# A change to a kernel

A Trainium2 kernel in Tile. Each change is traced through the code before it is run; then its result is given, and at the end why.

## The inputs

From the reference program:

~~~python
D_MODEL = 1024
BATCH = 1
SEQ = 256
DEPTH = 2
HEAD_DIM = 64
ROPE_THETA = 10000.0
SWA_HEADS = 16
SWA_KV_HEADS = 4
SWA_WINDOW = 128
SWA_BLOCK = 128
SWA_Q = SWA_HEADS * HEAD_DIM
SWA_KV = SWA_KV_HEADS * HEAD_DIM
SWA_IN = SWA_Q + 2 * SWA_KV
NSA_HEADS = 16
NSA_KV_HEADS = 4
CMP_LEN = 32
CMP_STRIDE = 16
CMP_HIDDEN = 256
SEL_BLOCK = 64
SEL_TOPN = 16
NSA_WINDOW = 512
NSA_QCHUNK = 32
SEL_FORCE = 1e4
NSA_Q = NSA_HEADS * HEAD_DIM
NSA_KV = NSA_KV_HEADS * HEAD_DIM
NSA_IN = NSA_Q + 6 * NSA_KV + 3 * NSA_HEADS
D_FF = 3584
N_EXPERTS = 8
TOP_K = 2
DN_ALPHA = (2 * DEPTH) ** 0.25
DN_BETA = (8 * DEPTH) ** -0.25
LN_EPS = 1e-5
NEG_INF = -1e30
N_EVEN = (DEPTH + 1) // 2
N_ODD = DEPTH // 2
kernel_name = 'hybrid_swa_sink_nsa_moe_deepnorm'
~~~

The reference program's inputs, by name, type and shape:

~~~text
x: float32 [1, 256, 1024]
a_w_in: float32 [1, 1024, 1536]
a_w_out: float32 [1, 1024, 1024]
a_sinks: float32 [1, 16]
b_w_in: float32 [1, 1024, 2608]
b_w_out: float32 [1, 1024, 1024]
b_cmp_pos_k: float32 [1, 32, 64]
b_cmp_pos_v: float32 [1, 32, 64]
b_cmp_k_w1: float32 [1, 2048, 256]
b_cmp_k_w2: float32 [1, 256, 64]
b_cmp_v_w1: float32 [1, 2048, 256]
b_cmp_v_w2: float32 [1, 256, 64]
ffn_w_gate: float32 [1, 1024, 3584]
ffn_w_up: float32 [1, 1024, 3584]
ffn_w_down: float32 [1, 3584, 1024]
moe_router: float32 [1, 1024, 8]
moe_w_gate: float32 [1, 8, 1024, 3584]
moe_w_up: float32 [1, 8, 1024, 3584]
moe_w_down: float32 [1, 8, 3584, 1024]
ln_gain: float32 [2, 2, 1024]
ln_bias: float32 [2, 2, 1024]
~~~

## The kernel

This version passes the check below. Parts that the changes do not touch are left out, as marked.

~~~python
from contextlib import ExitStack
import numpy as np
import concourse.bass as bass
import concourse.tile as tile
from concourse import mybir
from concourse._compat import with_exitstack
F32 = mybir.dt.float32
# ... lines 8 to 13 stand in the diff
P = 128
S = 256
NT = S // P
D = 1024
KT = D // P
HD = 64
NH = 16
NKV = 4
G = NH // NKV
DFF = 3584
FC = 512
NFC = DFF // FC
NE = 8
CMP_LEN = 32
CMP_STRIDE = 16
NCMP = (S - CMP_LEN) // CMP_STRIDE + 1
CP = 16
CMP_HID = 256
SWA_IN = 1536
NSA_IN = 2608
SCALE = HD ** -0.5
ALPHA = 4 ** 0.25
# ... lines 36 to 44 stand in the diff
    import ml_dtypes
    f32, bf16 = np.float32, ml_dtypes.bfloat16
    inv = f32(1.0) / (f32(10000.0) ** (np.arange(0, HD, 2, dtype=f32) / f32(HD)))
    ang = np.arange(S, dtype=f32)[:, None] * inv[None, :].astype(f32)
    cos, sin = np.cos(ang).astype(f32), np.sin(ang).astype(f32)
    rope = np.stack([np.concatenate([cos, cos], 1), np.concatenate([-sin, sin], 1)], 1)
    rope = np.concatenate([rope, rope * f32(SCALE)], 1)
    i, j = np.arange(P)[:, None], np.arange(P)[None, :]
    tri = np.where(j <= i, 0.0, NEG)
    upper = np.where(j > i, 0.0, NEG)
    masks = np.stack([np.concatenate([tri] * 4, 1),
                      np.concatenate([upper, tri] * 2, 1)], 1)
    eye = np.eye(P)
    before = (i < j) * 1.0
    bf = np.concatenate([eye, before, np.ones((P, P)), masks.reshape(P, -1)], 1)
# ... lines 60 to 66 stand in the diff
@with_exitstack
def trunk(ctx: ExitStack, tc: tile.TileContext, a, out, dbg=None):
    nc = tc.nc
    dbg = dbg or {}
    PE, ACT, DVE, POOL, SP = nc.tensor, nc.scalar, nc.vector, nc.gpsimd, nc.sync
    const = ctx.enter_context(tc.tile_pool(name="const", bufs=1))
    act = ctx.enter_context(tc.tile_pool(name="act", bufs=1))
    wts = ctx.enter_context(tc.tile_pool(name="wts", bufs=1))
    psum = ctx.enter_context(tc.tile_pool(name="psum", bufs=8, space=bass.MemoryType.PSUM))
    def bank(dtype=F32):
        return psum.tile([P, 512], dtype, name="ps", tag="ps")
    cbf = const.tile([P, 3 * P + 2 * 512], BF16, name="cbf")
# ... lines 79 to 88 stand in the diff
    def split(hi, lo, src):
        ACT.activation(hi, src, AF.Copy)
        DVE.tensor_tensor(lo, src, hi.bitcast(F32), op=OP.subtract)
    PART = 2048
    order, raws, ready = [], [], []
    state = {"loaded": 0, "ahead": RAW, "more": None, "there": 0, "grain": 1}
    def new_raw():
        pool, n = state["more"] or (None, 0)
        if state["there"] < n:
            state["there"] += 1
            return pool.tile([P, PART], F32, name="more", tag="more", bufs=n), 1
        return wts.tile([P, PART], F32, name="raw", tag="raw", bufs=RAW), 0
    def plan(src, exact=True, part=PART):
        kt, cols = src.shape[0] // P, src.shape[1]
        n = max(i for i in range(1, part // cols + 1) if kt % i == 0)
        for k0 in range(0, kt, n):
            order.append((src[k0 * P:(k0 + n) * P, :], n, cols, exact))
    def load():
        while state["loaded"] < len(order) and len(raws) < state["ahead"]:
            src, n, cols, exact = order[state["loaded"]]
            state["loaded"] += 1
            raw, there = new_raw()
            raw = raw[:, :n * cols].rearrange("p (k f) -> p k f", k=n)
            SP.dma_start(raw, src.rearrange("(k p) f -> p k f", p=P))
            raws.append((raw, exact, there))
    def feed():
        load()
        raw, exact, there = raws.pop(0)
        state["there"] -= there
        if exact:
            n, cols = raw.shape[1:]
            hi, lo = (wts.tile([P, PART], F32R, name=x, tag=x, bufs=LIVE)[:, :n * cols]
                      .rearrange("p (k f) -> p k f", k=n) for x in ("hi", "lo"))
            step = min(n, state["grain"])
            for k in range(0, n, step):
                split(hi[:, k:k + step, :], lo[:, k:k + step, :], raw[:, k:k + step, :])
            ready.append((hi, lo))
        else:
            ready.append((raw,))
        load()
    def take(count=1, spare=None):
        spare = max(0, LIVE - count) if spare is None else spare
        while (raws or state["loaded"] < len(order)) and len(ready) < count + spare:
            feed()
        parts = ready[:count]
        del ready[:count]
        return parts
    def mm3(ps, lhs, w, first, last):
        (xh, xl), (wh, wl) = lhs, w
        PE.matmul(ps, xh, wh, start=first, stop=False)
        PE.matmul(ps, xh, wl, start=False, stop=False)
        PE.matmul(ps, xl, wh, start=False, stop=last)
    def gemm(ps, T, part, k0, kt, cols=slice(None)):
        wh, wl = part
        for k in range(wh.shape[1]):
            mm3(ps, (T[0][:, k0 + k, :], T[1][:, k0 + k, :]), (wh[:, k, cols], wl[:, k, cols]),
                k0 + k == 0, k0 + k == kt - 1)
    def new_T():
        return tuple(act.tile([P, KT, P], F32R, name=n, tag=n, bufs=2) for n in ("Th", "Tl"))
    def transposed(src):
        T = new_T()
        for h in range(2):
            ps = bank().rearrange("p (k t) -> p k t", k=4)
            for k in range(4):
                PE.transpose(ps[:, k, :], src[:, (4 * h + k) * P:(4 * h + k + 1) * P], ident)
            split(T[0][:, 4 * h:4 * h + 4, :], T[1][:, 4 * h:4 * h + 4, :], ps)
        return T
    class Lazy(dict):
        def __init__(self, make):
            super().__init__()
            self.make = make
        def __missing__(self, t):
            self[t] = self.make(t)
            return self[t]
    def project(Ts, width, outs, whole=0):
        outs.update({t: bank()[:, :width] for t in range(NT)})
        k0 = 0
        if whole:
            Ts[0]
            parts = take(whole)
            for t in range(NT):
                for i, part in enumerate(parts):
                    gemm(outs[t], Ts[t], part, i * KT // whole, KT)
                    yield
        while not whole and k0 < KT:
            part, = take()
            for t in range(NT):
                gemm(outs[t], Ts[t], part, k0, KT)
                yield
            k0 += part[0].shape[1]
    def one(g):
        next(g, None)
        yield
    def after(n, g):
        for _ in range(n):
            yield
        yield from g
    def weave(main, *side):
        for _ in main:
            for g in side:
                next(g, None)
        return side
    def together(*gens):
        gens = list(gens)
        while gens:
            gens = [g for g in gens if next(g, gens) is not gens]
    def together_gen(*gens):
        gens = list(gens)
        while gens:
            gens = [g for g in gens if next(g, gens) is not gens]
            yield
    def run(*gens):
        for g in gens:
            yield from g
    class Norm:
# ... lines 204 to 210 stand in the diff
            self.gain, self.bias = gain, bias
            for dst, src in ((gain, a["ln_gain"]), (bias, a["ln_bias"])):
                ACT.dma_start(dst, src[i, j:j + 1, :].to_broadcast([P, D]))
        def load_raw(self):
            gb = wts.tile([P, PART], F32, name="raw", tag="raw", bufs=RAW)
            self.load(gb[:, :D], gb[:, D:])
# ... lines 217 to 234 stand in the diff
            if t == 1:
                Ts[0]
            self.apply(t)
    def out_half(oTs, norm, Ts):
        ps = [bank() for _ in range(NT)]
        parts = take(2, 1)
        for t in range(NT):
            for i, part in enumerate(parts):
                gemm(ps[t], oTs[t], part, i * KT // 2, KT)
            norm.add(t, 1, ps[t])
            norm.close(t, Ts)
    def keep(name, xs):
        if name in dbg:
            for t in range(NT):
                SP.dma_start(dbg[name][t * P:(t + 1) * P, :], xs[t])
    def rotate(pool, ps, t, n, scaled=0):
        A, B = (pool.tile([P, 8, HD], F32, name="rot", tag="pt", bufs=PT)[:, :n, :] for _ in range(2))
        H = HD // 2
        def tab(k, lo, hi):
            return rope[:, t, 2 * scaled + k, lo:hi].unsqueeze(1).to_broadcast([P, n, hi - lo])
        DVE.tensor_tensor(A, ps, tab(0, 0, HD), op=OP.mult)
        DVE.tensor_tensor(B[:, :, :H], ps[:, :, H:], tab(1, 0, H), op=OP.mult)
        DVE.tensor_tensor(B[:, :, H:], ps[:, :, :H], tab(1, H, HD), op=OP.mult)
        DVE.tensor_tensor(A, A, B, op=OP.add)
        return A
    def four_T(src):
        pb = bank().rearrange("p (k t) -> p k t", k=4)
        for g in range(4):
            PE.transpose(pb[:, g, :], src[:, g].rearrange("p a d -> p (a d)"), ident)
        return pb
    def queries(pool, dst, ps, t, gap=1):
        q = rotate(pool, ps.rearrange("p (h d) -> p h d", d=HD), t, 8, 1)
        qs = pool.tile([P, 8, 2, HD], F32R, name="qs", tag="p", bufs=PB)
        split(qs[:, :, 0, :], qs[:, :, 1, :], q)
        for _ in range(gap):
            yield
        for h in (0, 4):
            ACT.activation(dst[:, h:h + 4, :], four_T(qs[:, h:h + 4].bitcast(F32)), AF.Copy)
    def twice(k):
        return k.unsqueeze(2).to_broadcast([P, NKV, 2, HD])
    def keys(pool, hi, lo, ps, t):
        k = rotate(pool, ps, t, NKV)
        kd = pool.tile([P, 2, NKV, 2, HD], F32R, name="kd", tag="p", bufs=PB)
        split(kd[:, 0], kd[:, 1], twice(k))
        yield
# ... lines 280 to 291 left out
    def out_first(oTs, norm):
        ps, cur = [], []
        def add(j):
            if j == 0:
                ps.extend(bank() for _ in range(NT))
            if j % 4 == 0:
                cur[:] = take(1, 1 + j // 4)
            wh, wl = cur[0]
            for t in range(NT):
                mm3(ps[t], (oTs[t][0][:, j, :], oTs[t][1][:, j, :]), (wh[:, j % 4, :], wl[:, j % 4, :]),
                    j == 0, j == KT - 1)
                if j == KT - 1:
                    norm.add(t, 0, ps[t])
        return add
    def pairs(units, oTs, norm):
        add = out_first(oTs, norm)
# ... lines 308 to 322 left out
    def plan_swiglu(w):
        back = None
        for wg, wu, wd in w:
            for c in range(NFC):
# ... lines 327 to 331 left out
                back = wd[f, :]
# ... lines 333 to 351 left out
    Ts = Lazy(lambda t: transposed(xs[t]))
# ... lines 353 to 363 left out
    with tc.tile_pool(name="swa", bufs=1) as pool:
        PT, PB = 6, 6
# ... lines 366 to 373 left out
        def unit(t, j):
            g, nk = j // 2, (t + 1) * P
            hs = slice(2 * j, 2 * j + 2)
            mx = pool.tile([P, 6, 2], F32, name="mx", bufs=6)
            p = pool.tile([P, 2, S], F32, name="p", tag="p2", bufs=5)[:, :, :nk]
            ps = bank()[:, :2 * nk]
            s = ps.rearrange("p (h k) -> p h k", h=2)
            PE.matmul(ps, identb, (mask_band if t else mask_tri)[:, :2 * nk], start=True, stop=False,
                      skip_group_check=True)
            for i in range(2):
                for part in range(2):
                    PE.matmul(s[:, i, :], qT[t][:, 2 * j + i, :], kT[:, part, g, :nk], start=False,
                              stop=i == 1 and part == 1, skip_group_check=True)
            DVE.tensor_reduce(mx[:, 0, :], s, axis=AX.X, op=OP.max, negate=True)
            DVE.tensor_tensor(mx[:, 1, :], mx[:, 0, :], nsink[:, 1, hs], op=OP.min)
            for i in range(2):
                ACT.activation(p[:, i, :], s[:, i, :], AF.Exp, bias=mx[:, 1, i:i + 1], accum_out=mx[:, 4, i:i + 1])
            yield
            DVE.tensor_tensor(mx[:, 2, :], mx[:, 1, :], nsink[:, 0, hs], op=OP.add)
            ACT.activation(mx[:, 3, :], mx[:, 2, :], AF.Exp)
            DVE.tensor_tensor(mx[:, 5, :], mx[:, 3, :], mx[:, 4, :], op=OP.add)
            DVE.reciprocal(mx[:, 5, :], mx[:, 5, :])
            for i in range(2):
                DVE.tensor_scalar(p[:, i, :], p[:, i, :], mx[:, 5, i:i + 1], None, op0=OP.mult)
            yield
            pb = bank()[:, :2 * nk]
            for k in range(t + 1):
                for i in range(2):
                    n = 2 * k + i
                    PE.transpose(pb[:, n * P:(n + 1) * P], p[:, i, k * P:(k + 1) * P], ident)
            pt = pool.tile([P, 2 * S], F32, name="pt", tag="pt", bufs=PT)[:, :2 * nk]
            ACT.activation(pt, pb, AF.Copy)
            yield
            po = bank()
            for k in range(t + 1):
                for i in range(2):
                    n = 2 * k + i
                    PE.matmul(po[i * HD:(i + 1) * HD, :P], v[:, k, g, :], pt[:, n * P:(n + 1) * P],
                              start=k == 0, stop=k == t, skip_group_check=True)
            split(oTs[t][0][:, j, :], oTs[t][1][:, j, :], po[:, :P])
        ps_kv, ps_q = {}, [{}, {}]
        for _ in project(Ts, 512, ps_kv, 4):
            pass
        together(*weave(project(Ts, 512, ps_q[0]), run(*(keys_values(ps_kv[t], t) for t in range(NT)))))
        oTs = Lazy(lambda t: new_T())
        norm = Norm(xs, 0, 0).load_raw()
        att = pairs(lambda j: [unit(0, j), unit(1, j)], oTs, norm)
# ... lines 421 to 430 stand in the diff
            if whole:
                parts = take(2)
                for t in range(n):
                    for i, part in enumerate(parts):
                        gemm(ps[t], Ts[t], part, i * KT // 2, KT)
            else:
                for i in range(2):
                    part, = take()
                    for t in range(n):
                        gemm(ps[t], Ts[t], part, i * KT // 2, KT)
        def down(c, hTs, ys, last, between=None):
            def add(t, i, part):
                for k in range(2):
                    for o in range(2):
                        mm3(ys[t][o], (hTs[t][0][:, 2 * i + k, :], hTs[t][1][:, 2 * i + k, :]),
                            (part[0][:, k, o * 512:(o + 1) * 512], part[1][:, k, o * 512:(o + 1) * 512]),
                            c == 0 and i + k == 0, c == NFC - 1 and i + k == 2)
            if last is None:
                for i in range(2):
                    part, = take()
                    for t in range(n):
                        add(t, i, part)
                    if i == 0 and between:
                        between()
            else:
                if between:
                    between()
                parts = take(2)
                for t in range(n):
                    for i, part in enumerate(parts):
                        add(t, i, part)
                    last(t, ys[t])
        back = None
        for job, (Ts, follow, last) in enumerate(jobs):
            ys = None
            for c in range(NFC):
                gs = [bank() for _ in range(n)]
                gate_up(gs, Ts, c == 0)
                hs = []
                for t in range(n):
                    h = pool.tile([P, FC], F32, name="h", bufs=n + 1)
                    ACT.activation(h, gs[t], AF.Silu)
                    hs.append(h)
                us = [bank() for _ in range(n)]
                gate_up(us, Ts, False)
                for t in range(n):
                    DVE.tensor_tensor(hs[t], hs[t], us[t], op=OP.mult)
                hTs = []
                def turn():
                    for t in range(n):
                        ps = bank().rearrange("p (k t) -> p k t", k=4)
                        for k in range(4):
                            PE.transpose(ps[:, k, :], hs[t][:, k * P:(k + 1) * P], ident)
                        hT = [pool.tile([P, 4, P], F32R, name=x, tag=x, bufs=hbufs) for x in ("hTh", "hTl")]
                        split(hT[0], hT[1], ps)
                        hTs.append(hT)
                if back:
                    back(turn)
                else:
                    turn()
                if ys is None:
                    ys = [[bank() for _ in range(2)] for _ in range(n)]
                follow(c)
                back = (lambda between=None, c=c, hTs=hTs, ys=ys, last=last:
                        down(c, hTs, ys, last if c == NFC - 1 else None, between))
# ... lines 496 to 510 stand in the diff
        posT = pool.tile([P, 2, CMP_LEN // 2], F32, name="posT")
        posn = pool.tile([CMP_LEN // 2, 2, P], F32, name="posn")
        for k, pos in enumerate(("b_cmp_pos_k", "b_cmp_pos_v")):
            ACT.dma_start(posn[:, k, :], a[pos][0].rearrange("(k s) d -> k (s d)", s=2))
        wk2 = pool.tile([P, 2, 2, HD], F32, name="wk2")
        wv2 = pool.tile([P, 2, HD], F32, name="wv2")
        for e in range(2):
            ACT.dma_start(wk2[:, :, e, :], a["b_cmp_k_w2"][0].rearrange("(k p) d -> p k d", p=P))
        ACT.dma_start(wv2, a["b_cmp_v_w2"][0].rearrange("(k p) d -> p k d", p=P))
        gate = pool.tile([P, NT, NH, 3], F32, name="gate")
        kT = pool.tile([P, 2, NKV, 2, S], F32R, name="kT")
        v = pool.tile([P, NT, 2, NKV, HD], F32, name="v")
        qT = [pool.tile([P, NH, P], F32R, name=f"qT{t}") for t in range(NT)]
        kcc = pool.tile([P, NKV, 2, CP], F32R, name="kcc")
        vcc = pool.tile([P, 2, 4, 2, HD], F32, name="vcc")
        cT = [pool.tile([P, NKV, S], F32, name="cT", tag="p", bufs=PB) for _ in range(2)]
        def blocks_in(ps, t):
            ps = ps.rearrange("p (h d) -> p h d", d=HD)
            ds = []
            for k in range(2):
                src = rotate(pool, ps[:, :NKV, :], t, NKV) if k == 0 else ps[:, NKV:, :]
                d = pool.tile([P, NKV, 2, HD], F32, name="d", tag="pt", bufs=PT)
                ACT.activation(d, twice(src), AF.Copy)
                ds.append(d)
            yield
            for k in range(2):
                (ACT.copy if k else DVE.tensor_copy)(cT[k][:, :, t * P:(t + 1) * P], four_T(ds[k]))
        def compress():
            C = NKV * CP
            pb = bank()
            for k in range(2):
                PE.transpose(pb[:, k * 16:(k + 1) * 16], posn[:, k, :], ident[:16, :16])
            DVE.tensor_copy(posT, pb[:, :32].rearrange("p (a b) -> p a b", a=2))
            hc = bank().rearrange("p (k h) -> p k h", k=2)[:C]
            Xs = []
            for k in range(2):
                X = pool.tile([P, CMP_LEN // 2, NKV, CP], F32, name="X", tag="p", bufs=PB)
                POOL.memset(X[:, CMP_LEN // 4:, :, NCMP:], 0.0)
                for s in range(2):
                    rows = slice(s * HD, (s + 1) * HD)
                    for hf in range(2):
                        n, ls = CP - hf, slice(hf * 8, (hf + 1) * 8)
                        src = cT[k][rows].rearrange("p g (c l) -> p g l c", l=CMP_STRIDE)[:, :, s::2, hf:]
                        DVE.tensor_tensor(
                            X[rows, ls, :, :n].rearrange("p l g c -> p g l c"), src[:, :, :, :n],
# ... lines 556 to 651 left out
        def unit(t, j, heads):
# ... lines 653 to 669 left out
            for i in range(n):
                for br in range(2):
                    ACT.activation(p[:, i, br, :], s[:, i, br, :], AF.Exp, bias=mx[:, 0, i, br:br + 1],
                                   accum_out=mx[:, 1, i, br:br + 1])
            yield
            DVE.reciprocal(mx[:, 2], mx[:, 1])
            DVE.tensor_tensor(mx[:, 2], mx[:, 2], gate[:, t, hs, 1:3], op=OP.mult)
            for i in range(n):
                for br in range(2):
                    DVE.tensor_scalar(p[:, i, br, :], p[:, i, br, :], mx[:, 2, i, br:br + 1], None, op0=OP.mult)
            yield
            steps = [(i, br, k) for k in range(t + 1) for br in range(2) for i in range(n)]
            pb = bank()
            for m, (i, br, k) in enumerate(steps):
                PE.transpose(pb[:, m * P:(m + 1) * P], p[:, i, br, k * P:(k + 1) * P], ident)
            pt = pool.tile([P, 512], F32, name="pt", tag="pt", bufs=PT)
            ACT.activation(pt, pb, AF.Copy)
            yield
            if heads[0] == 0:
                sums[t, j] = bank()[:, :P]
            po = sums[t, j]
            for m, (i, br, k) in enumerate(steps):
                h = heads[i]
                PE.matmul(po[h * HD:(h + 1) * HD, :], v[:, k, br, g, :], pt[:, m * P:(m + 1) * P],
                          start=k + br == 0, stop=False, skip_group_check=True)
            if heads[-1] == 1:
                PE.matmul(po, vcc[:, j // 4, j % 4].rearrange("p e d -> p (e d)"), pcT[:, t, j // 4, :], start=False,
                          stop=True, skip_group_check=True)
                split(oTs[t][0][:, j, :], oTs[t][1][:, j, :], po)
        ps = [{} for _ in range(6)]
        for _ in project(Ts, 512, ps[0], 2):
            pass
        comp = compress()
        together(*weave(project(Ts, 512, ps[1]), run(*(blocks_in(ps[0][t], t) for t in range(NT)), one(comp))))
        together(*weave(project(Ts, 280, ps[2]), run(one(comp), *(selected(ps[1][t], t) for t in range(NT)))))
        next(comp)
        together(*weave(project(Ts, 280, ps[3]), run(*(window(ps[2][t], t) for t in range(NT)))))
        next(comp)
        together(*weave(project(Ts, 512, ps[4]), run(one(comp), *(window_gates(ps[3][t], t) for t in range(NT)), one(comp))))
        oTs = Lazy(lambda t: new_T())
        norm = Norm(xs, 1, 0).load_raw()
        att = pairs(lambda j: [unit(1, j, (0,)), unit(1, j, (1,)), unit(0, j, (0, 1))], oTs, norm)
        rest = weave(project(Ts, 512, ps[5]),
                     run(one(comp), *(queries(pool, qT[t][:, 0:8, :], ps[4][t], t) for t in range(NT))), after(3, att))
        together(compressed(0), *rest,
# ... lines 715 to 772 stand in the diff
    most = moe.tile([P, 1], F32, name="most")
# ... lines 774 to 855 stand in the diff
    for t in range(NT):
        for h in range(2):
            norm.stats(t, h)
        norm.apply(t)
        SP.dma_start(out[0, t * P:(t + 1) * P, :], acc[t])
_INS = ["x", "a_w_in", "a_w_out", "a_sinks", "b_w_in", "b_w_out", "b_cmp_pos_k", "b_cmp_pos_v",
        "b_cmp_k_w1", "b_cmp_k_w2", "b_cmp_v_w1", "b_cmp_v_w2", "ffn_w_gate", "ffn_w_up", "ffn_w_down",
        "moe_router", "moe_w_gate", "moe_w_up", "moe_w_down", "ln_gain", "ln_bias"]
def kernel(**inputs):
    import concourse.bacc as _bacc
    from concourse.bass_utils import run_bass_kernel_spmd as _run
    nc = _bacc.Bacc("TRN2", target_bir_lowering=False, num_devices=1)
    given = {n: np.ascontiguousarray(inputs[n]) for n in _INS}
    given.update(constants())
    arrays, aps = {}, {}
# ... lines 871 to 873 left out
    out = nc.dram_tensor("out_0", (1, S, D), F32, kind="ExternalOutput").ap()
# ... lines 875 to 878 left out
~~~

## The check

Each version is built for the chip and then run in the instruction-level simulator with its race detector on. The run must end, and the outputs must be finite and agree with the reference within bounds. A version can fail by a data race, a semaphore race, a deadlock, NaN or inf, wrong values, a read of memory that it has not written, or a refusal by the build. The simulator fills memory that was never written with NaN and refuses most reads of bytes that still belong to an earlier tile. Tile gives a tile its slot at its first write; tiles of one tag take their slots in the order in which the code first writes them, while other ready work may be reordered; a deadlock over slots is found when the kernel is built.

## Change 1, to the kernel above

~~~diff
--- before.py
+++ after.py
@@ -8,6 +8,7 @@
 F32R = mybir.dt.float32r
 BF16 = mybir.dt.bfloat16
 I32 = mybir.dt.int32
+U32 = mybir.dt.uint32
 AF = mybir.ActivationFunctionType
 OP = mybir.AluOpType
 AX = mybir.AxisListType
@@ -36,9 +37,9 @@
 EPS = 1e-5
 NEG = -1e30
 CAP = 128
-RAW = 5
+RAW = 6
 LIVE = 3
-MORE = 4
+MORE = 6
 LAG = 3
 GRAIN = 8
 def constants():
@@ -60,7 +61,7 @@
     c = np.arange(CP)[None, :]
     seen = ((CMP_STRIDE * c + CMP_LEN - 1 <= np.arange(S)[:, None]) & (c < NCMP)) * 1.0
     cmp_mask = np.stack([np.where(seen > 0, 0.0, NEG), seen], 1)
-    fl = np.concatenate([eye, np.broadcast_to(j, (P, P)), np.broadcast_to(np.arange(NE)[None, :], (P, NE)),
+    fl = np.concatenate([eye, np.broadcast_to(j + 1, (P, P)), np.broadcast_to(np.arange(NE)[None, :], (P, NE)),
                          np.full((P, 1), -0.5), (i // CP == np.arange(8)[None, :]) * 1.0], 1)
     return {"rope": rope.astype(f32), "cbf": bf.astype(bf16), "cf": fl.astype(f32),
             "cmask": cmp_mask.astype(f32)}
@@ -79,10 +80,10 @@
     cf = const.tile([P, 2 * P + NE + 9], F32, name="cf")
     rope = const.tile([P, NT, 4, HD], F32, name="rope")
     cmask = const.tile([P, NT, 2, CP], F32, name="cmask")
-    xs = [act.tile([P, D], F32, name="x", tag="x", bufs=4) for _ in range(NT)]
+    xs = [act.tile([P, D], F32, name=f"x{t}") for t in range(NT)]
     SP.dma_start(cf[:, :P], a["cf"][:, :P])
     SP.dma_start(xs[0], a["x"][0, :P, :])
-    ident, iota, iota8, mhalf, own = (
+    ident, iota1, iota8, mhalf, own = (
         cf[:, :P], cf[:, P:2 * P], cf[:, 2 * P:2 * P + NE], cf[:, 2 * P + NE:2 * P + NE + 1], cf[:, 2 * P + NE + 1:])
     identb, before, ones = cbf[:, :P], cbf[:, P:2 * P], cbf[:, 2 * P:3 * P]
     mask_tri, mask_band = (cbf[:, 3 * P + 512 * k:3 * P + 512 * (k + 1)] for k in range(2))
@@ -204,7 +205,6 @@
         def __init__(self, xs, i, j):
             self.xs = xs
             self.at = i, j
-            self.pre = [act.tile([P, D], F32, name="x", tag="x", bufs=4) for _ in range(NT)]
             self.st = [act.tile([P, 2, 6], F32, name="st", bufs=2) for _ in range(NT)]
         def load(self, gain, bias):
             i, j = self.at
@@ -217,18 +217,21 @@
             return self
         def add(self, t, h, ps):
             s = slice(h * 512, (h + 1) * 512)
-            DVE.scalar_tensor_tensor(self.pre[t][:, s], self.xs[t][:, s], ALPHA, ps, op0=OP.mult, op1=OP.add)
+            DVE.scalar_tensor_tensor(self.xs[t][:, s], self.xs[t][:, s], ALPHA, ps, op0=OP.mult, op1=OP.add)
             self.stats(t, h)
         def stats(self, t, h):
-            DVE.bn_stats(self.st[t][:, h, :], self.pre[t][:, h * 512:(h + 1) * 512])
-        def apply(self, t):
+            DVE.bn_stats(self.st[t][:, h, :], self.xs[t][:, h * 512:(h + 1) * 512])
+        def moments(self, t):
             mv = act.tile([P, 4], F32, name="mv", bufs=2)
             DVE.bn_aggr(mv[:, 0:2], self.st[t])
             DVE.tensor_scalar_add(mv[:, 2:3], mv[:, 1:2], EPS)
             POOL.tensor_tensor(mv[:, 3:4], mv[:, 2:3], mhalf, op=OP.pow)
+            return mv
+        def apply(self, t):
+            mv = self.moments(t)
             for h in range(2):
                 s = slice(h * 512, (h + 1) * 512)
-                v = self.pre[t][:, s]
+                v = self.xs[t][:, s]
                 DVE.scalar_tensor_tensor(v, v, mv[:, 0:1], self.gain[:, s], op0=OP.subtract, op1=OP.mult)
                 DVE.scalar_tensor_tensor(v, v, mv[:, 3:4], self.bias[:, s], op0=OP.mult, op1=OP.add)
         def close(self, t, Ts):
@@ -421,10 +424,8 @@
         rest = weave(project(Ts, 512, ps_q[1]),
                      run(*(queries(pool, qT[t][:, 0:8, :], ps_q[0][t], t) for t in range(NT))), after(2, att))
         together(*rest, *(after(t, queries(pool, qT[t][:, 8:16, :], ps_q[1][t], t, 3)) for t in range(NT)))
-    x1 = norm.pre
-    Ts = Lazy(lambda t: transposed(x1[t]))
+    Ts = Lazy(lambda t: transposed(xs[t]))
     out_half(oTs, norm, Ts)
-    xs = x1
     keep("x1", xs)
     def swiglu(pool, jobs, n, hbufs):
         def gate_up(ps, Ts, whole):
@@ -496,15 +497,21 @@
         back()
     with tc.tile_pool(name="ffn", bufs=1) as pool:
         norm = Norm(xs, 0, 1).load_raw()
-        x2 = norm.pre
-        Tb = Lazy(lambda t: transposed(x2[t]))
+        Tb = Lazy(lambda t: transposed(xs[t]))
         def add_ffn(t, ys):
             for o in range(2):
                 norm.add(t, o, ys[o])
             norm.close(t, Tb)
         swiglu(pool, [(Ts, lambda c: None, add_ffn)], NT, 2 * NT)
-    xs, Ts = norm.pre, Tb
+    Ts = Tb
     keep("x2", xs)
+    rt = const.tile([P, KT, NE], F32, name="rt")
+    gbT = const.tile([P, 2, KT], F32, name="gbT")
+    zeros = const.tile([P, P], BF16, name="zeros")
+    POOL.memset(zeros, 0.0)
+    ACT.dma_start(rt, a["moe_router"][0].rearrange("(k p) e -> p k e", p=P))
+    for k, v in enumerate(("ln_gain", "ln_bias")):
+        ACT.dma_start(gbT[:, k, :], a[v][1, 0, :].rearrange("(k p) -> p k", p=P))
     SP.dma_start(cmask, a["cmask"].rearrange("(t p) k c -> p t k c", p=P))
     with tc.tile_pool(name="nsa", bufs=1) as pool:
         PT, PB = 8, 4
@@ -715,58 +722,197 @@
                  *(after(t, queries(pool, qT[t][:, 8:16, :], ps[5][t], t, 3)) for t in range(NT)),
                  after(7, compressed(1)))
     moe = ctx.enter_context(tc.tile_pool(name="moe", bufs=1))
-    state.update(more=(moe, MORE), ahead=RAW + MORE, grain=GRAIN)
-    x3 = norm.pre
-    Ts = Lazy(lambda t: transposed(x3[t]))
-    out_half(oTs, norm, Ts)
-    xs = x3
+    state.update(more=(moe, MORE), ahead=RAW + MORE)
+    top, hot, w2t, slot = (moe.tile([P, NT] + n, F32, name=name) for name, n in (
+        ("top", [8]), ("hot", [2, NE]), ("w2t", [4]), ("slot", [NE])))
+    gates = moe.tile([P, NT, NE, 3], BF16, name="gates")
+    gate = moe.tile([P, NT, 2, NE], F32, name="gate")
+    idx = moe.tile([P, NT, 8], U32, name="idx")
+    asg = moe.tile([P, NT, NE], F32, name="asg")
+    asb = moe.tile([P, NT, NE], BF16, name="asb")
+    x3p = [moe.tile([P, 3, D], BF16, name=f"x3p{t}") for t in range(NT)]
+    zs, yTs, logits = {}, {}, {}
+    def centre(t, mv):
+        zs[t] = act.tile([P, D], F32, name="z", tag="Th", bufs=2)
+        for h in range(2):
+            s = slice(h * 512, (h + 1) * 512)
+            DVE.tensor_scalar(zs[t][:, s], xs[t][:, s], mv[:, 0:1], mv[:, 3:4], op0=OP.subtract, op1=OP.mult)
+    def turn(t):
+        yT = yTs[t] = act.tile([P, KT, P], F32, name="yT", tag="Tl", bufs=2)
+        for h in range(2):
+            ps = bank().rearrange("p (k t) -> p k t", k=4)
+            for k in range(4):
+                PE.transpose(ps[:, k, :], zs[t][:, (4 * h + k) * P:(4 * h + k + 1) * P], ident)
+            for k in range(4):
+                i = 4 * h + k
+                if t and h:
+                    DVE.tensor_scalar(yT[:, i, :], ps[:, k, :], gbT[:, 0, i:i + 1], gbT[:, 1, i:i + 1],
+                                      op0=OP.mult, op1=OP.add)
+                else:
+                    ACT.activation(yT[:, i, :], ps[:, k, :], AF.Identity, scale=gbT[:, 0, i:i + 1],
+                                   bias=gbT[:, 1, i:i + 1])
+    def router(t):
+        logits[t] = bank()[:, :NE]
+        for k in range(KT):
+            PE.matmul(logits[t], yTs[t][:, k, :], rt[:, k, :], start=k == 0, stop=k == KT - 1)
+    def top2(t):
+        DVE.max(top[:, t], logits[t])
+        DVE.max_index(idx[:, t], top[:, t], logits[t])
+        DVE.tensor_tensor(hot[:, t], iota8.unsqueeze(1).to_broadcast([P, 2, NE]),
+                          idx[:, t, :2].unsqueeze(2).to_broadcast([P, 2, NE]), op=OP.is_equal)
+        DVE.tensor_tensor(asb[:, t], hot[:, t, 0], hot[:, t, 1], op=OP.add)
+        DVE.tensor_tensor(asg[:, t], hot[:, t, 0], hot[:, t, 1], op=OP.add)
+    def place(t):
+        ps = bank()[:, :NE]
+        for k in range(t):
+            PE.matmul(ps, ones, asb[:, k, :], start=k == 0, stop=False)
+        PE.matmul(ps, before, asb[:, t, :], start=t == 0, stop=True)
+        DVE.scalar_tensor_tensor(slot[:, t], ps, 1.0, asg[:, t], op0=OP.add, op1=OP.mult)
+    def share(t):
+        d, e, f, r = (w2t[:, t, k:k + 1] for k in range(4))
+        DVE.tensor_tensor(d, top[:, t, 1:2], top[:, t, 0:1], op=OP.subtract)
+        ACT.activation(e, d, AF.Exp)
+        DVE.tensor_scalar_add(f, e, 1.0)
+        DVE.reciprocal(f, f)
+        DVE.tensor_tensor(r, e, f, op=OP.mult)
+        g, rest = gate[:, t, 0], gate[:, t, 1]
+        DVE.tensor_scalar(g, hot[:, t, 0], f, None, op0=OP.mult)
+        DVE.scalar_tensor_tensor(g, hot[:, t, 1], r, g, op0=OP.mult, op1=OP.add)
+        DVE.tensor_copy(gates[:, t, :, 0], g)
+        DVE.tensor_tensor(rest, g, gates[:, t, :, 0], op=OP.subtract)
+        DVE.tensor_copy(gates[:, t, :, 1], rest)
+        DVE.tensor_tensor(gates[:, t, :, 2], rest, gates[:, t, :, 1], op=OP.subtract)
+    def natural(t):
+        for h in range(2):
+            s = slice(h * 512, (h + 1) * 512)
+            for x, y, op in ((zs[t], norm.gain, OP.mult), (xs[t], norm.bias, OP.add)):
+                (POOL if t > h else DVE).tensor_tensor(xs[t][:, s], x[:, s], y[:, s], op=op)
+            ACT.activation(x3p[t][:, 0, s], xs[t][:, s], AF.Copy)
+    def rest(t, h, k):
+        s = slice(h * 512, (h + 1) * 512)
+        if k == 0:
+            DVE.tensor_tensor(zs[t][:, s], xs[t][:, s], x3p[t][:, 0, s], op=OP.subtract)
+            ACT.activation(x3p[t][:, 1, s], zs[t][:, s], AF.Copy)
+        else:
+            DVE.tensor_tensor(x3p[t][:, 2, s], zs[t][:, s], x3p[t][:, 1, s], op=OP.subtract)
+    class Expert:
+        def __init__(self, slot_e, gate_e):
+            self.slot, self.gate = slot_e, gate_e
+            self.banks = {}
+        def cover(self):
+            for h in range(2):
+                self.banks[h] = bank()
+                PE.matmul(self.banks[h], zeros, cbf[:, :512], start=True, stop=False, skip_group_check=True)
+        def gather(self):
+            pick = moe.tile([P, NT, CAP], BF16, name="pick", bufs=2)
+            self.T = new_T()
+            def choose(t):
+                DVE.tensor_scalar(pick[:, t, :], iota1, self.slot(t), None, op0=OP.is_equal)
+            def product(ps, h, k, part, t, **how):
+                f = slice((4 * h + k) * P, (4 * h + k + 1) * P)
+                PE.matmul(ps[:, k * P:(k + 1) * P], x3p[t][:, part, f], pick[:, t, :], **how)
+            choose(0)
+            if self.banks:
+                for h in range(2):
+                    for part in range(3):
+                        for k in range(4):
+                            product(self.banks[h], h, k, part, 0, start=False, stop=False, skip_group_check=True)
+                    if h == 0:
+                        yield
+            choose(1)
+            if self.banks:
+                yield
+            for h in range(2):
+                if self.banks:
+                    ps = self.banks[h]
+                    for part in range(3):
+                        for k in range(4):
+                            product(ps, h, k, part, 1, start=False, stop=part == 2, skip_group_check=True)
+                else:
+                    ps = bank()
+                    for k in range(4):
+                        for part in range(3):
+                            for t in range(NT):
+                                product(ps, h, k, part, t, start=part + t == 0, stop=part + t == 3)
+                split(*(x[:, 4 * h:4 * h + 4, :] for x in self.T), ps.rearrange("p (k s) -> p k s", k=4))
+                yield
+            ps = bank(BF16)
+            for t in range(NT):
+                PE.transpose(ps[:, t * P:(t + 1) * P], pick[:, t, :], identb)
+            self.back = moe.tile([P, NT, P], F32R, name="back", bufs=2)
+            ACT.activation(self.back, ps[:, :NT * P].rearrange("p (t q) -> p t q", t=NT), AF.Copy)
+            ps = bank()
+            for t in range(NT):
+                PE.matmul(ps[:, :3], pick[:, t, :], self.gate(t), start=t == 0, stop=t == NT - 1)
+            self.share = moe.tile([P, 1], F32, name="share", bufs=2)
+            DVE.tensor_reduce(self.share, ps[:, :3], axis=AX.X, op=OP.add)
+        def combine(self, _, ys):
+            yh, yl = (act.tile([P, D], F32R, name=x, tag=x, bufs=2) for x in ("Th", "Tl"))
+            for o, y in enumerate(ys):
+                s = slice(o * 512, (o + 1) * 512)
+                ACT.activation(yh[:, s], y, AF.Identity, scale=self.share)
+                DVE.scalar_tensor_tensor(yl[:, s], y, self.share, yh[:, s].bitcast(F32), op0=OP.mult, op1=OP.subtract)
+            for o in range(2):
+                s = slice(o * 512, (o + 1) * 512)
+                for t in range(NT):
+                    ps = bank()
+                    PE.matmul(ps, self.back[:, t, :], yh[:, s], start=True, stop=False)
+                    PE.matmul(ps, self.back[:, t, :], yl[:, s], start=False, stop=True)
+                    DVE.tensor_tensor(acc[t][:, s], acc[t][:, s], ps, op=OP.add)
+    experts = [Expert(lambda t, e=e: slot[:, t, e:e + 1], lambda t, e=e: gates[:, t, e, :])
+               for e in range(dbg.get("experts", NE))]
+    class Coming:
+        def __init__(self, e, steps):
+            self.e, self.steps = e, steps
+        def __getitem__(self, t):
+            next(self.steps, None)
+            return self.e.T
+        def finish(self):
+            for _ in self.steps:
+                pass
+    coming = [Coming(x, x.gather()) for x in experts]
+    ps = [bank() for _ in range(NT)]
+    parts = take(2, 1)
+    for i, part in enumerate(parts):
+        gemm(ps[0], oTs[0], part, i * KT // 2, KT)
+    with tc.manual_schedule(engines={PE.engine, DVE.engine, POOL.engine, ACT.engine}):
+        norm.add(0, 1, ps[0])
+        centre(0, norm.moments(0))
+        gemm(ps[1], oTs[1], parts[0], 0, KT)
+        gemm(ps[1], oTs[1], [x[:, :2] for x in parts[1]], 4, KT)
+        turn(0)
+        gemm(ps[1], oTs[1], [x[:, 2:] for x in parts[1]], 6, KT)
+        natural(0)
+        experts[0].cover()
+        router(0)
+        norm.add(1, 1, ps[1])
+        mv = norm.moments(1)
+        rest(0, 0, 0)
+        centre(1, mv)
+        rest(0, 1, 0)
+        top2(0)
+        turn(1)
+        place(0)
+        natural(1)
+        router(1)
+        next(coming[0].steps)
+        rest(0, 0, 1)
+        rest(0, 1, 1)
+        rest(1, 0, 0)
+        rest(1, 1, 0)
+        rest(1, 0, 1)
+        rest(1, 1, 1)
+        top2(1)
+        place(1)
+        next(coming[0].steps)
+        feed()
+        feed()
+        for t in range(NT):
+            share(t)
     keep("x3", xs)
     if dbg.get("stop") == "x3":
         return
-    rt = moe.tile([P, KT, NE], F32, name="rt")
-    rt2 = moe.tile([P, KT, 2, NE], F32R, name="rt2")
-    ACT.dma_start(rt, a["moe_router"][0].rearrange("(k p) e -> p k e", p=P))
-    split(rt2[:, :, 0, :], rt2[:, :, 1, :], rt)
-    lg = moe.tile([P, NT, NE], F32, name="lg")
-    for t in range(NT):
-        ps = bank()
-        for k in range(KT):
-            for part in range(2):
-                PE.matmul(ps[:, :2 * NE], Ts[t][part][:, k, :], rt2[:, k].rearrange("p a e -> p (a e)"),
-                          start=k + part == 0, stop=k + part == KT)
-        low = moe.tile([P, NE], F32, name="low", bufs=2)
-        DVE.tensor_copy(low, ps[:, NE:2 * NE])
-        DVE.tensor_tensor(lg[:, t, :], ps[:, :NE], low, op=OP.add)
-    def b8(x):
-        return x.unsqueeze(2).to_broadcast([P, NT, NE])
-    io = iota8.unsqueeze(1).to_broadcast([P, NT, NE])
-    top = moe.tile([P, 2, NT], F32, name="top")
-    hot = moe.tile([P, 2, NT, NE], F32, name="hot")
-    tmp = moe.tile([P, NT, NE], F32, name="tmp")
-    idx = moe.tile([P, NT], F32, name="idx")
-    for k in range(2):
-        DVE.tensor_reduce(top[:, k, :], lg, axis=AX.X, op=OP.max)
-        DVE.tensor_tensor(tmp, lg, b8(top[:, k, :]), op=OP.is_lt)
-        DVE.scalar_tensor_tensor(tmp, tmp, 100.0, io, op0=OP.mult, op1=OP.add)
-        DVE.tensor_reduce(idx, tmp, axis=AX.X, op=OP.min)
-        DVE.tensor_tensor(hot[:, k], io, b8(idx), op=OP.is_equal)
-        if k == 0:
-            DVE.scalar_tensor_tensor(lg, hot[:, 0], -3e38, lg, op0=OP.mult, op1=OP.add)
-    w2t = moe.tile([P, 4, NT], F32, name="w2t")
-    DVE.tensor_tensor(w2t[:, 0, :], top[:, 1, :], top[:, 0, :], op=OP.subtract)
-    ACT.activation(w2t[:, 1, :], w2t[:, 0, :], AF.Exp)
-    asg = moe.tile([P, NT, NE], F32, name="asg")
-    asb = moe.tile([P, NT, NE], BF16, name="asb")
-    DVE.tensor_tensor(asb, hot[:, 0], hot[:, 1], op=OP.add)
-    DVE.tensor_tensor(asg, hot[:, 0], hot[:, 1], op=OP.add)
-    ps = bank()
-    slot = moe.tile([P, NT, NE], F32, name="slot")
-    PE.matmul(ps[:, 0:NE], before, asb[:, 0, :], start=True, stop=True)
-    PE.matmul(ps[:, NE:2 * NE], ones, asb[:, 0, :], start=True, stop=False, skip_group_check=True)
-    PE.matmul(ps[:, NE:2 * NE], before, asb[:, 1, :], start=False, stop=True, skip_group_check=True)
-    DVE.scalar_tensor_tensor(slot, ps[:, :2 * NE].rearrange("p (t e) -> p t e", t=NT), 1.0, asg,
-                             op0=OP.add, op1=OP.mult)
-    DVE.tensor_scalar_add(slot, slot, -1.0)
+    acc = xs
     ps = bank()
     for t in range(NT):
         PE.matmul(ps[:, :NE], ones, asb[:, t, :], start=t == 0, stop=t == NT - 1)
@@ -774,82 +920,35 @@
     count = moe.tile([P, 1], I32, name="count")
     DVE.tensor_reduce(most, ps[:, :NE], axis=AX.X, op=OP.max)
     DVE.tensor_copy(count, most)
-    xhl = [moe.tile([P, 2, D], F32R, name=f"xhl{t}") for t in range(NT)]
-    for t in range(NT):
-        split(xhl[t][:, 0, :], xhl[t][:, 1, :], xs[t])
-    gates = moe.tile([P, NT, NE], F32, name="gates")
-    DVE.tensor_scalar_add(w2t[:, 2, :], w2t[:, 1, :], 1.0)
-    DVE.reciprocal(w2t[:, 2, :], w2t[:, 2, :])
-    DVE.tensor_tensor(w2t[:, 3, :], w2t[:, 1, :], w2t[:, 2, :], op=OP.mult)
-    DVE.tensor_tensor(gates, hot[:, 0], b8(w2t[:, 2, :]), op=OP.mult)
-    DVE.tensor_tensor(tmp, hot[:, 1], b8(w2t[:, 3, :]), op=OP.mult)
-    DVE.tensor_tensor(gates, gates, tmp, op=OP.add)
     norm = Norm(xs, 1, 1)
-    acc = norm.pre
-    for t in range(NT):
-        ACT.activation(acc[t], xs[t], AF.Copy, scale=ALPHA)
-    norm.load(*(act.tile([P, D], F32, name="x", tag="x", bufs=4) for _ in range(2)))
-    class Expert:
-        def __init__(self, slot_e, gate_e):
-            self.slot, self.gate = slot_e, gate_e
-        def gather(self):
-            pick = moe.tile([P, NT, CAP], F32R, name="pick", bufs=2)
-            for t in range(NT):
-                DVE.tensor_scalar(pick[:, t, :], iota, self.slot(t), None, op0=OP.is_equal)
-            self.T = new_T()
-            for h in range(2):
-                for part in range(2):
-                    ps = bank().rearrange("p (k s) -> p k s", k=4)
-                    for k in range(4):
-                        f = slice((4 * h + k) * P, (4 * h + k + 1) * P)
-                        for t in range(NT):
-                            PE.matmul(ps[:, k, :], xhl[t][:, part, f], pick[:, t, :], start=t == 0, stop=t == NT - 1)
-                    (DVE.tensor_copy if part else ACT.copy)(self.T[part][:, 4 * h:4 * h + 4, :], ps)
-            ps = bank()
-            for t in range(NT):
-                PE.transpose(ps[:, t * P:(t + 1) * P], pick[:, t, :].bitcast(F32), ident)
-            self.back = moe.tile([P, NT, P], F32R, name="back", bufs=2)
-            ACT.activation(self.back, ps[:, :NT * P].rearrange("p (t q) -> p t q", t=NT), AF.Copy)
-            ps = bank()
-            for t in range(NT):
-                PE.matmul(ps[:, :1], pick[:, t, :].bitcast(F32), self.gate(t), start=t == 0, stop=t == NT - 1)
-            self.share = moe.tile([P, 1], F32, name="share", bufs=2)
-            DVE.tensor_copy(self.share, ps[:, :1])
-        def combine(self, _, ys):
-            parts = []
-            for y in ys:
-                yh, yl = (moe.tile([P, 512], F32R, name=x, tag=x, bufs=2) for x in ("yh", "yl"))
-                ACT.activation(yh, y, AF.Identity, scale=self.share)
-                DVE.scalar_tensor_tensor(yl, y, self.share, yh.bitcast(F32), op0=OP.mult, op1=OP.subtract)
-                parts.append((yh, yl))
-            for o, (yh, yl) in enumerate(parts):
-                s = slice(o * 512, (o + 1) * 512)
-                for t in range(NT):
-                    ps = bank()
-                    PE.matmul(ps, self.back[:, t, :], yh, start=True, stop=False)
-                    PE.matmul(ps, self.back[:, t, :], yl, start=False, stop=True)
-                    DVE.tensor_tensor(acc[t][:, s], acc[t][:, s], ps, op=OP.add)
-    experts = [Expert(lambda t, e=e: slot[:, t, e:e + 1], lambda t, e=e: gates[:, t, e:e + 1])
-               for e in range(dbg.get("experts", NE))]
-    experts[0].gather()
     def job(e):
         def follow(c):
+            if e + c == 0:
+                for t in range(NT):
+                    ACT.activation(acc[t], xs[t], AF.Copy, scale=ALPHA)
+                state["grain"] = GRAIN
             if c == NFC - 2 and e + 1 < len(experts):
-                experts[e + 1].gather()
-        return Lazy(lambda t: experts[e].T), follow, experts[e].combine
+                coming[e + 1].finish()
+            if c == NFC - 1 and e + 1 == len(experts):
+                gb = moe.tile([P, PART], F32, name="more", tag="more", bufs=MORE)
+                norm.load(gb[:, :D], gb[:, D:])
+                state["more"] = None
+        return coming[e], follow, experts[e].combine
     swiglu(moe, [job(e) for e in range(len(experts))], 1, 2)
     if dbg.get("over", True):
         over = nc.values_load(count[0:1, :], min_val=0, max_val=S)
         with tc.If(over > CAP):
             DVE.tensor_scalar_add(slot, slot, -float(CAP))
             with tc.For_i(0, NE, 1) as e:
-                own_e = moe.tile([P, 2, NT, 1], F32, name="own_e")
-                DVE.tensor_copy(own_e[:, 0], slot[:, :, bass.ds(e, 1)])
-                DVE.tensor_copy(own_e[:, 1], gates[:, :, bass.ds(e, 1)])
-                x = Expert(lambda t: own_e[:, 0, t, :], lambda t: own_e[:, 1, t, :])
-                x.gather()
+                own_e = moe.tile([P, NT, 1], F32, name="own_e")
+                own_g = moe.tile([P, NT, 1, 3], BF16, name="own_g")
+                DVE.tensor_copy(own_e, slot[:, :, bass.ds(e, 1)])
+                DVE.tensor_copy(own_g, gates[:, :, bass.ds(e, 1), :])
+                x = Expert(lambda t: own_e[:, t, :], lambda t: own_g[:, t, 0, :])
+                for _ in x.gather():
+                    pass
                 del order[:], raws[:], ready[:]
-                state.update(loaded=0, there=0)
+                state.update(loaded=0)
                 plan_swiglu([tuple(a[w][0, bass.ds(e, 1)].rearrange("a r c -> (a r) c")
                                    for w in ("moe_w_gate", "moe_w_up", "moe_w_down"))])
                 swiglu(moe, [(Lazy(lambda t: x.T), lambda c: None, x.combine)], 1, 2)
~~~

### Trace

**Step 1. Hunks in diff order.**
1. Adds `U32`.
2. `RAW` goes 5→6 and `MORE` 4→6, which are slot counts of tags "raw" and "more".
3. The `cf` index columns become `j + 1`, and `iota` becomes `iota1`.
4. `xs` become two separate tiles; tag "x" with 4 slots goes.
5. `Norm` loses `pre`, so `add`, `stats` and `apply` work in place on `xs`. `moments` is split off.
6. The attention and ffn epilogues use `xs` in place of `norm.pre`.
7. New const tiles `rt`, `gbT`, `zeros`.
8. The MoE head is rewritten: `x3p[t]` [128,3,1024] BF16, `zs` on tag "Th", `yT` on tag "Tl", the router, top-2, slots, gates, `Expert.gather` as a generator, `cover`, and a `manual_schedule` block.
9. The MoE tail: `acc = xs`, `job` with `coming`, norm gain/bias in a "more" tile, and an overflow loop with `own_e` and `own_g`.

**Step 2. In-place `xs`.** Does anything need the old `xs` after `norm.add` overwrites it? `scalar_tensor_tensor(self.xs[t][:, s], self.xs[t][:, s], ALPHA, ps, ...)` reads and writes the same elements at the same positions. `out_first` adds half 0 at `j == KT - 1`, and half 1 is added later. The transposes feeding `Ts` for attention have been traced by then, so Tile's write-after-read tracking holds the add behind them. This closes.

**Step 3. Slot numbering.** `slot = (ps + 1.0) * asg`: the first token of an expert gets 1 and an unassigned one gets 0. `iota1` runs 1..128, so 0 never matches. The overflow path subtracts 128, turning 129 into 1 and 0 into -128. For t=1, `place` adds `ones` × `asb[0]` (start is `t == 0` of an empty prefix, so `k == 0` starts) and then `before` with `start=t == 0`, which is False. Counts are right.

**Step 4. Slots of "Th" and "Tl".** Each has two slots, held by `oTs[0]` and `oTs[1]`. `centre(0)` first writes `zs[0]` after `gemm(ps[0], oTs[0], ...)`, the last readers of `oTs[0]`. Could it need the slot of `oTs[1]`, whose last reader `gemm(ps[1], ..., 6, KT)` sits behind `turn(0)` on TensorE? Slots come from the free pool, and the one of `oTs[0]` is free. `centre(1)` follows `norm.add(1, 1, ps[1])`, which is behind all of `ps[1]`. No cycle appears.

**Step 5. Who writes `x3p` before it is read?** Three writers exist, by part:
- part 0: `ACT.activation(x3p[t][:, 0, s], xs[t][:, s], AF.Copy)` in `natural(t)`;
- part 1: `ACT.activation(x3p[t][:, 1, s], zs[t][:, s], AF.Copy)` in `rest(t, h, 0)`;
- part 2: `DVE.tensor_tensor(x3p[t][:, 2, s], ...)` in `rest(t, h, 1)` only.

The order of calls in the `manual_schedule` block for t=0 is `natural(0)`, `rest(0, 0, 0)`, `rest(0, 1, 0)`, ..., `place(0)`, `natural(1)`, `router(1)`, `next(coming[0].steps)`, `rest(0, 0, 1)`, `rest(0, 1, 1)`.

The generator has not been started earlier: `coming = [Coming(x, x.gather()) for x in experts]` only creates it. So the first `next` runs from the top: it makes `pick`, calls `choose(0)` (reads `slot[:, 0]`, written by `place(0)`, fine), finds `self.banks` filled by `experts[0].cover()`, and enters h=0.

**Step 6. That first `next`, by hand.** The loop is `for part in range(3): for k in range(4): product(self.banks[h], h, k, part, 0, ...)`, and the yield comes only after it, at `if h == 0: yield`.
- part 0, k 0..3: reads `x3p[0][:, 0, 0:512]`, written.
- part 1, k 0..3: reads `x3p[0][:, 1, 0:512]`, written by `rest(0, 0, 0)`.
- part 2, k 0: reads `x3p[0][:, 2, 0:128]`; k 3 reads columns 384..511. The sole writer of these is `rest(0, 0, 1)`, the next statement.

Could the scheduler place that write first? Dependencies follow the traced order, so the matmul read is traced before the write and the write becomes a write-after-read behind it. The block also fixes the order on TensorE and VectorE. So the matmul reads bytes that no instruction has written for this tile. Each `x3p` tile is allocated once, so no earlier trip filled it. The moe pool opens after the nsa pool closes, so the bytes are either never written or still belong to an earlier tile. Both are refused.

**Step 7. The second `next`.** It handles h=1 parts 0..2 and `choose(1)`, after `rest(0, 1, 1)`, `rest(1, ...)` and `place(1)`. These reads are covered, so only half 0 is early.

**Step 8. Remaining places.**
- `cover` starts each bank with a full 512-column zeros product and `start=True`; later products use `start=False`, so accumulation matches the Trainium skill's PSUM page, where the first matmul clears the bank's bits and later ones add.
- GpSimd work (`pow`, `natural` for t=1, h=0, the memset of `zeros`) is on SBUF only, so its lack of PSUM access is not touched.
- VectorE in `top2` and `place` takes one PSUM tensor input each. `max_index` has the PSUM logits as its one PSUM input.
- `coming[0]`'s third and fourth `next` come from `Ts[t]` in `gate_up`, filling `T` columns 0..3 before part 0 and 4..7 before part 1.
- `follow` at `e + c == 0` scales `xs` after `x3p` is complete.
- The `gb` tile is taken when only the two down parts of the last chunk remain, so "more" has free slots. `state["more"] = None` makes the dropped `there=0` harmless.
- Space: about +24 KiB from raw slots, against -8 for tag "x", -4 for `xhl`→`x3p`, -8 for `yh`/`yl`. The total cannot be formed with the parts left out.

**Step 9. Weighing.** The early read of part 2 in half 0 of token tile 0 is certain on every schedule, because it lies in the traced order and not in timing. NaN or an earlier tile's values in the banks and so in expert 0's `T` would follow from it, but the read itself comes first. The forecast is a failure by reading memory that has not been written.

Verdict before the run: it reads memory that it has not written, or goes out of bounds (chance of passing: 4 in 100).

### Result

The version read memory that it had not written, or went out of bounds.

~~~text
RuntimeError: Attempt to read data for sbuf tensor x3p0_4576 (id: 518) accessed memory that's potentially conflicting with
  - kT_2923 (line 528, id: 328)
~~~

## Trying a fix

Steps 5 and 6 found this fault. The message's `x3p0` is token tile 0 of `x3p`, and `kT_2923` is the attention tile whose bytes it now overlies. A repair can write part 2 of half 0 before the first `next(coming[0].steps)`; swapping those two calls does so.

~~~diff
--- before.py
+++ after.py
@@ -896,6 +896,6 @@
         natural(1)
         router(1)
+        rest(0, 0, 1)
         next(coming[0].steps)
-        rest(0, 0, 1)
         rest(0, 1, 1)
         rest(1, 0, 0)
~~~

All three parts of half 0 are written before the first `next`, and `rest(0, 1, 1)` still precedes the second, which reads half 1. The moved VectorE write needs only `zs[0]` and part 1, both produced earlier, so it adds no wait on later TensorE work. No tile or bank is added. What remains is a fault hidden behind the stopped run, in the new router, combine or overflow loop; the printed order there shows none, so a pass is likely. Chance of passing: 83 in 100.

The patched version passed the check.

The run confirms that with `rest(0, 0, 1)` first the build and simulator pass; the patched version was not run on a chip. The swap cures the fault and takes nothing out of the change. It gives up only having `choose(0)` ahead of that one VectorE subtraction, and of the half 0 products only those of part 2 need the subtraction, while all need `choose(0)`. The printed code shows no other place to mend: `rest(0, 1, 1)` already precedes the second `next`, and later gathers follow every `rest` call.

## Why change 1 failed

The check's own rule decides the case: most reads of bytes that still belong to an earlier tile are refused, and this one was. The kernel before the change had no part 2: its `split(xhl[t][:, 0, :], xhl[t][:, 1, :], xs[t])` came before any gather.

By the code, a chip would be harmed (not run): the products would add stale bytes, read as BF16, into expert 0's bank, and nothing later replaces that sum.

The trace in hindsight. Step 6 decided it, by walking the first `next` up to its yield. The deciding steps 5 and 6 hold. Recounted: h = 0 covers columns 0 to 511, and k 3 reads 384 to 511; only `rest(t, h, 1)` writes part 2; `POOL` takes `natural` work only at t = 1, h = 0; raw slots add 3 × 8 = 24 KiB.

The result settles step 6's either-or, "never written or still belong to an earlier tile": it was the second. Step 8's claim about the `gb` tile leans on the partly left-out `plan_swiglu`, and step 6's about `manual_schedule` on how the builder treats it. The verdict needs only the traced order. The trace named no second fault, and the patched version showed none.

To carry over. When work is cut into a generator stepped by hand, list for each `next` every buffer part it reads up to its yield, and check that the writer of each part is called before the read, either before that `next` or earlier inside it.
